# A change to a kernel

A Trainium2 kernel in raw Bass. Each change is traced through the code before it is run; then its result is given, and at the end why.

## The inputs

From the reference program:

~~~python
D_MODEL = 1024
BATCH = 1
SEQ = 1024
DEPTH = 2
DEC_BATCH = 8
DEC_SEQ = 8
PAST_LEN = 8192
PAGE_SIZE = 128
N_AB_LAYERS = (DEPTH + 1) // 2
N_CD_LAYERS = DEPTH // 2
D_A = D_MODEL // 2
CONV_A = 3
N_HEADS_B = 8
NOPE_DIM = 64
ROPE_DIM = 32
V_DIM = 64
Q_RANK = 384
KV_RANK = 256
ROPE_THETA = 10000.0
Q_BLOCK = 128
D_C = D_MODEL // 2
CONV_C = 31
D_D = D_MODEL // 2
G_D = 8
CHUNK = 128
D_FF = ((8 * D_MODEL // 3 + 255) // 256) * 256
D_IN_AB = 3 * D_A + Q_RANK + KV_RANK + ROPE_DIM
D_MIX_AB = D_A + N_HEADS_B * V_DIM
D_IN_CD = 2 * D_C + 2 * D_D
D_MIX_CD = D_C + D_D
EPS = 1e-6
NEG_INF = -1e30
SCALE_B = (NOPE_DIM + ROPE_DIM) ** -0.5
kernel_name = 'hybrid_shortconv_mla_conformer_gmlp_step'
~~~

The reference program's inputs, by name, type and shape:

~~~text
x_prompt: float32 [1, 1024, 1024]
x_sample: float32 [8, 8, 1024]
cache_ckv: float32 [1, 640, 128, 256]
cache_kpe: float32 [1, 640, 128, 32]
state_conv_a: float32 [1, 8, 2, 512]
state_conv_c: float32 [1, 8, 30, 512]
page_table: int32 [8, 64]
c_prompt: float32 [1, 1024]
c_sample: float32 [8, 1024]
w_mod: float32 [2, 1024, 6144]
b_mod: float32 [2, 6144]
norm_mix_pre: float32 [2, 1024]
norm_mix_post: float32 [2, 1024]
norm_ffn_pre: float32 [2, 1024]
norm_ffn_post: float32 [2, 1024]
w_in_ab: float32 [1, 1024, 2208]
conv_a_w: float32 [1, 3, 512]
q_norm: float32 [1, 384]
w_q_up: float32 [1, 384, 768]
kv_norm: float32 [1, 256]
w_kv_up: float32 [1, 256, 1024]
w_out_ab: float32 [1, 1024, 1024]
w_in_cd: float32 [1, 1024, 2048]
conv_c_w: float32 [1, 31, 512]
conv_c_b: float32 [1, 512]
ln_c_g: float32 [1, 512]
ln_c_b: float32 [1, 512]
ln_v_g: float32 [1, 512]
ln_v_b: float32 [1, 512]
w_spatial: float32 [1, 8, 128, 128]
b_spatial: float32 [1, 8, 128]
w_out_cd: float32 [1, 1024, 1024]
w_ffn_gate: float32 [2, 1024, 2816]
w_ffn_up: float32 [2, 1024, 2816]
w_ffn_down: float32 [2, 2816, 1024]
~~~

## The kernel

This version passes the check below. Parts that the changes do not touch are left out, as marked.

~~~python
from contextlib import ExitStack
import numpy as np
import concourse.bass as bass
from concourse import mybir
ALU = mybir.AluOpType
ACT = mybir.ActivationFunctionType
AX = mybir.AxisListType
F32 = mybir.dt.float32
F32R = mybir.dt.float32r
I32 = mybir.dt.int32
ds = bass.ds
P = 128
D = 1024
KD = D // P
NPR = 1024
NB, NT = 8, 8
NSA = NB * NT
T = NPR + NSA
Q = T // 4
DA = 512
KA = DA // P
NH, NOPE, ROPE, VD = 8, 64, 32, 64
QR, KR = 384, 256
# ... lines 24 to 54 left out
class Link:
    def __init__(self, eng, sem, base=0):
        self.eng, self.sem, self.base, self.n = eng, sem, base, 0
# ... lines 58 to 63 left out
class Core:
    def __init__(self, nc, a, o):
# ... lines 66 to 86 left out
        self.w_kv_up = a["w_kv_up"]
# ... lines 88 to 114 left out
class Stage(ExitStack):
    def __init__(self, nc):
        super().__init__()
        self.owned = []
        self.callback(self.clear, nc)
# ... lines 120 to 122 left out
def sems(nc, cm, *names):
    made = [nc.alloc_semaphore(f"{n}_{nc.next_id()}") for n in names]
    cm.owned += made
    return made
def tile(nc, cm, name, shape, dt=F32, side="left"):
# ... lines 128 to 132 left out
        ins = pe.matmul(c.ps[32 * q:32 * q + 32, bank, 0:Q], c.ones[:, 0:32], sq[:, q * Q:(q + 1) * Q],
                        start=start, stop=stop, skip_group_check=True)
# ... lines 135 to 137 left out
        ins = pe.matmul(c.ps[:, bank + q, 0:Q], c.first_rows[32 * q:32 * q + 32, :], packed[32 * q:32 * q + 32, :],
                        start=True, stop=True)
    return ins
class Stream:
    def __init__(self, c, cm, K, KM=P):
        nc = c.nc
        self.c, self.K = c, K
        self.raw = [tile(nc, cm, f"w_raw{u}", [P, K, KM]) for u in range(2)]
        self.w = [tile(nc, cm, f"w_split{u}", [P, 2, K, KM], F32R) for u in range(2)]
        self.loaded = sems(nc, cm, "w_loaded0", "w_loaded1")
        self.hi_done = sems(nc, cm, "w_hi0", "w_hi1")
        self.lo_done = sems(nc, cm, "w_lo0", "w_lo1")
        self.computed, self.emptied, self.passed = sems(nc, cm, "computed", "emptied", "passed")
    def set(self, u):
        return self.c.ps[:, 4 * u:4 * u + 4, 0:Q]
    def load(self, sp, u, turn, src, m=P):
        sp.wait_ge(self.lo_done[u], turn + 1)
        apart(sp, self.passed)
        sp.dma_start(self.raw[u][:, :, 0:m], src).then_inc(self.loaded[u], 16)
    def hi(self, act, u, turn, n, m=P):
        act.wait_ge(self.loaded[u], 16 * turn + 16)
        act.wait_ge(self.computed, n + 1)
        act.activation(self.w[u][:, 0, :, 0:m], self.raw[u][:, :, 0:m], ACT.Copy).then_inc(self.hi_done[u], 1)
# ... lines 161 to 172 left out
    def products(self, pe, u, turn, n, HS, m=P):
# ... lines 174 to 176 left out
def three_pass(pe, ps, bank, w, HS, K, col, m, k0=0, k1=None):
# ... lines 178 to 238 left out
def stage_tail(c, HS, l, w_out, spill, hid_spill, nxt, out, ring, split, w_ahead):
# ... lines 240 to 247 left out
    with Stage(nc) as cm:
        raw = ring[0]
# ... lines 250 to 288 left out
        down_hi, down_lo, downs, freed, y_set, f_squared, f_taken, turned, o_copied = sems(
# ... lines 290 to 415 left out
        def turn_out(pe, t):
# ... lines 417 to 430 left out
            ins.then_inc(turned, 1)
        def copy_out(eng, t):
            n = P if t < NTO - 1 else NSA
            eng.wait_ge(turned, t - EARLY + 1)
# ... lines 435 to 461 left out
        def _(sp):
            def early_load(t):
                u = early_raw[t]
                if t in early_wait:
                    sp.wait_ge(w_lo, early_wait[t])
                apart(sp, sp_passed)
                sp.dma_start(early_view[u].rearrange("p (k n) -> p k n", k=KD), early_src(t)).then_inc(w_in[u], 16)
            def load_parts(m):
# ... lines 470 to 473 left out
                for u in range(2):
                    if m == 0:
                        sp.wait_ge(w_lo, KD + 3 + u)
# ... lines 477 to 487 left out
            def load_down(t):
# ... lines 489 to 493 left out
                sp.dma_start(raw[t % 2][:, :], wd_d[DOWN_ROWS[t] * P:(DOWN_ROWS[t] + 1) * P, :]).then_inc(down_in[t % 2], 16)
# ... lines 495 to 503 left out
            def store_x(p, q):
# ... lines 505 to 512 left out
                sp.dma_start(spill[:, :, qs(q)], Y[:, :, qs(q)]).then_inc(x_stored, 16)
# ... lines 514 to 535 left out
            sp.dma_start(two(late_x(2)), spill[:, 4:6, qs(3)]).then_inc(late_in[0], 16)
            sp.wait_ge(y_added, 28)
            sp.dma_start(two(late_x(3)), spill[:, 6:8, qs(3)]).then_inc(late_in[1], 16)
# ... lines 539 to 568 left out
            if out:
                for r in range(2):
                    sp.dma_start(x_end[r][:, :, :], spill[:, KH * r:KH * r + KH, qs(3)]).then_inc(last_in[r], 16)
            for q in range(3):
# ... lines 573 to 577 left out
                if nxt and q == 2:
                    sp.wait_ge(a_lo, 2)
                    for i in range(2, 4):
                        sp.dma_start(two(last_x(i)), spill[:, 2 * i:2 * i + 2, qs(3)]).then_inc(last_in[i - 2], 16)
# ... lines 582 to 595 left out
        def _(pe):
            def product(n, t, q):
# ... lines 598 to 601 left out
                pe.wait_ge(w_lo, t + 1)
# ... lines 603 to 748 left out
        def _(act):
# ... lines 750 to 774 left out
            def square_x(p, q, i):
# ... lines 776 to 784 left out
                else:
# ... lines 786 to 790 left out
                    if p == 0 and m == 1:
                        act.wait_ge(w_lo, KD)
# ... lines 793 to 1042 left out
            def down_high(t):
# ... lines 1044 to 1060 left out
                act.activation(slots[DOWN_SLOT[t]][:, 0, :], raw[t % 2][:, :], ACT.Copy).then_inc(down_hi, 1)
# ... lines 1062 to 1156 left out
        def _(pool):
            def early_lo(t):
# ... lines 1159 to 1161 left out
                pool.tensor_tensor(w[:, 1, :], early_view[u], w[:, 0, :].bitcast(F32), ALU.subtract).then_inc(w_lo, 1)
# ... lines 1163 to 1191 left out
            def down_low(t):
                w = slots[DOWN_SLOT[t]]
                pool.wait_ge(down_hi, t + 1)
                pool.tensor_tensor(w[:, 1, :], raw[t % 2][:, :], w[:, 0, :].bitcast(F32), ALU.subtract).then_inc(down_lo, 1)
# ... lines 1196 to 1226 left out
            pool.sem_inc(w_lo, ready)
# ... lines 1228 to 1668 left out
        ins = pe.matmul(c.ps[CP * kk:CP * kk + CP, bank, :], c.cpad[:, k0 + kk, :], panel[:, kk, :], start=start, stop=stop,
                        skip_group_check=True)
# ... lines 1671 to 1673 left out
def stage_begin(c, X, spill, x_spilled):
    nc = c.nc
    with Stage(nc) as cm:
# ... lines 1677 to 1720 left out
        def _(sp):
# ... lines 1722 to 1742 left out
            sp.dma_start(spill[:, KS:KD, :], X[:, KS:KD, :]).then_inc(x_spilled, 16)
        @block.gpsimd
        def _(pool):
# ... lines 1746 to 1748 left out
            for u in range(2):
                pool.wait_ge(w_hi, u + 1)
                pool.tensor_tensor(c.w_front[u][:, 1, :], c.raw_front[u][:, :], c.w_front[u][:, 0, :].bitcast(F32),
                                   ALU.subtract).then_inc(w_lo, 1)
        @block.scalar
        def _(act):
# ... lines 1755 to 1782 left out
            for u in range(2):
                act.wait_ge(w_in[u], 16)
                act.activation(c.w_front[u][:, 0, :], c.raw_front[u][:, :], ACT.Copy).then_inc(w_hi, 1)
# ... lines 1786 to 1844 left out
        def _(dve):
# ... lines 1846 to 1876 left out
            for t in range(XT + 1):
                n = held(t)
                ins = dve.tensor_scalar(c.x_scale[0:n, t * P:t * P + n], c.ident[0:n, 0:n], r[0:n, t:t + 1], None, ALU.mult)
# ... lines 1880 to 1892 left out
FRONT = ([("cq", s) for s in range(3)] + [("ckv", s) for s in range(2)] + [("kpe", 0)]
         + [("gi", 0), ("xa", 0), ("gi", 1), ("xa", 1), ("go", 0), ("gi", 2), ("xa", 2), ("go", 1), ("gi", 3), ("xa", 3),
            ("go", 2), ("go", 3)])
def front_column(t):
    kind, s = FRONT[t]
# ... lines 1898 to 1904 stand in the diff
    QP = NPR - 3 * Q
    NFT = len(FRONT)
    NSL, NBK = 4, 5
    N = 4 * NFT
    NTL = NPR // P + 1
    units = [(t, q) for q in range(4) for t in range(NSL)] + [(t, q) for t in range(NSL, NFT) for q in range(4)]
    at = {u: n for n, u in enumerate(units)}
    by_act = [FRONT[t][0] not in ("xa", "go") for t, q in units]
    freed_count = [sum(b == by_act[n] for b in by_act[:n + 1]) for n in range(N)]
    p_at = sorted([4 * (i + 1) for i in range(N // 4)] + [42, 58])
# ... lines 1915 to 1917 left out
    token_at = {34 + 2 * t: t for t in range(NTL)}
    hi_after = {4: 12, 5: 13, 6: 14, 7: 15} | {t: 4 * t - 13 for t in range(8, NFT)}
    turn_at = {p + 1: i for i, p in enumerate(p_at)}
    half_at = {p_at[i - 1]: 2 * i for i in range(1, NPL)}
    load_at = {hi_after[t - 2]: t for t in range(6, NFT)}
    with Stage(nc) as cm:
        raw, w, rs = c.raw_front, c.w_front, c.x_scale
# ... lines 1925 to 1928 left out
        last = tile(nc, cm, "z_last", [P, KA, 18])
        last_t = tile(nc, cm, "z_last_t", [18, DA])
# ... lines 1931 to 1940 left out
        (w_hi, w_lo, h_made, h_hi, h_lo, s_step, computed, freed_act, freed_dve, squared, added, summed, rooted, inverse,
         normed, kpe_set, swapped, sin_set, rope_step, tok_turned, tok_copied, x_out, tables) = sems(
            nc, cm, "w_hi", "w_lo", "h_made", "h_hi", "h_lo", "s_step", "computed", "freed_act", "freed_dve", "squared",
            "added", "summed", "rooted", "inverse", "normed", "kpe_set", "swapped", "sin_set", "rope_step", "tok_turned",
            "tok_copied", "x_out", "tables")
        cm.owned.append(x_spilled)
        (p_half, p_copied, p_turned, p_summed, p_set, conv_step, last_set, last_turned, last_out, stored) = sems(
            nc, cm, "p_half", "p_copied", "p_turned", "p_summed", "p_set", "conv_step", "last_set", "last_turned",
            "last_out", "stored")
# ... lines 1950 to 1958 left out
        def square_slot(n):
            t, q = units[n]
            return 2 * q + t - 1 if n < 16 else 8 + q
        @block.sync
        def _(sp):
            def load(t):
                if t >= 4:
                    sp.wait_ge(w_lo, t - 3)
                sp.dma_start(raw[t % 2][:, :].rearrange("p (k n) -> p k n", k=KD), w_cols(w_d, front_column(t))
# ... lines 1968 to 1975 left out
            def store_tokens(t):
                sp.wait_ge(tok_copied, 2 * t + 2)
                if t < NTL - 1:
                    sp.dma_start(c.new_ckv_p[0, 0, t * P:(t + 1) * P, :], ct[t % 2][:, :]).then_inc(t_out[t % 2], 16)
                    sp.dma_start(c.new_kpe_p[0, 0, t * P:(t + 1) * P, :], kt[t % 2][:, :]).then_inc(t_out[t % 2], 16)
                else:
                    sp.dma_start(c.new_ckv_s[0].rearrange("b t r -> (b t) r"), ctok[:, :]).then_inc(t_out[t % 2], 16)
                    sp.dma_start(c.new_kpe_s[0].rearrange("b t r -> (b t) r"), kt[t % 2][0:NSA, :]).then_inc(t_out[t % 2], 16)
            sp.dma_start(tab[64:128, :], c.rope.rearrange("a r t -> (a r) t")).then_inc(tables, 16)
# ... lines 1985 to 1988 left out
            sp.dma_start(spill[:, 0:KS, :], X[:, 0:KS, :]).then_inc(x_out, 16)
            for n in range(N + 2):
                if n in half_at:
                    load_panel(half_at[n])
                if n in load_at:
                    load(load_at[n])
                if n in half_at:
# ... lines 1996 to 2001 stand in the diff
            sp.wait_ge(stored, 32)
            sp.wait_ge(x_out, 16)
            sp.wait_ge(t_out[0], 32 * 5)
            sp.wait_ge(t_out[1], 32 * 4)
        @block.tensor
        def _(pe):
            def product(n):
                t, q = units[n]
                if n >= NBK:
                    wait_free(pe, n - NBK)
                if t >= 2:
                    pe.wait_ge(w_lo, t - 1)
# ... lines 2014 to 2030 left out
            def swap(q):
# ... lines 2032 to 2036 left out
                pe.matmul(c.ps[64:96, 5, 0:Q], c.swap, kq[64:96, qs(q)], start=True, stop=True).then_inc(swapped, 1)
            def turn_tokens(t):
                n = P if t < NTL - 1 else NSA
# ... lines 2040 to 2042 left out
                else:
                    pe.wait_ge(tok_copied, 2 * t)
                for k in range(2):
                    pe.transpose(c.ps[0:n, 5, k * P:(k + 1) * P], ckv[:, k, t * P:t * P + n], c.ident)
                pe.transpose(c.ps[0:n, 5, 2 * P:2 * P + ROPE], kq[64:96, t * P:t * P + n],
                             c.ident[64:96, 64:96]).then_inc(tok_turned, 1)
# ... lines 2049 to 2054 left out
            def turn_panel(i):
# ... lines 2056 to 2058 left out
                for m in range(MW // P):
                    ins = pe.transpose(c.ps[:, 7, m * P:(m + 1) * P], c.mod_tok[:, m * P:(m + 1) * P], c.ident)
                ins.then_inc(p_turned, 1)
            for n in range(N + 2):
                if n in sum_at:
                    sum_squares(sum_at[n])
                if n in swap_at:
                    swap(swap_at[n])
                if n in token_at:
# ... lines 2068 to 2082 stand in the diff
                act.wait_ge(h_made, k + 1)
                act.activation(HS[:, 0, k, 0:Q], hr[k % 4], ACT.Identity, bias=c.mod[:, M_SHM + k, 0:1]).then_inc(h_hi, 1)
            def high(q, k):
                n = Q if q < 3 else QP
# ... lines 2087 to 2090 left out
            def to_hi(t):
# ... lines 2092 to 2094 left out
                act.activation(w[t % NSL][:, 0, :], raw[t % 2][:, :], ACT.Copy).then_inc(w_hi, 1)
            def empty(n):
                t, q = units[n]
                kind, s = FRONT[t]
                act.wait_ge(computed, n + 1)
                if kind in ("cq", "ckv"):
                    width = QR if kind == "cq" else KR
                    if s == 0:
                        dst = ss[kind == "ckv"][:, qs(q)]
# ... lines 2104 to 2111 left out
                    dst = (cq if kind == "cq" else ckv)[:, s, qs(q)]
                    act.activation(dst, bank(n), ACT.Copy).then_inc(freed_act, 1)
                elif kind == "kpe":
                    act.activation(kq[64:96, qs(q)], bank(n)[96:128], ACT.Copy).then_inc(kpe_set, 1)
# ... lines 2116 to 2131 left out
            def copy_tokens(t):
# ... lines 2133 to 2137 left out
                act.activation(dst, c.ps[0:n, 5, 0:KR], ACT.Copy).then_inc(tok_copied, 1)
                act.activation(kt[t % 2][0:n, :], c.ps[0:n, 5, KR:KR + ROPE], ACT.Copy).then_inc(tok_copied, 1)
# ... lines 2140 to 2143 left out
            act.wait_ge(x_spilled, 16)
# ... lines 2145 to 2165 left out
        def _(pool):
# ... lines 2167 to 2171 left out
            def to_lo(t):
                pool.wait_ge(w_hi, t - 1)
                pool.tensor_tensor(w[t % NSL][:, 1, :], raw[t % 2][:, :], w[t % NSL][:, 0, :].bitcast(F32), ALU.subtract
                                   ).then_inc(w_lo, 1)
            def add(n):
                t, q = units[n]
                m = square_slot(n)
                pool.wait_ge(squared, sum(FRONT[u][0] in ("cq", "ckv") for u, _ in units[:n + 1]))
# ... lines 2180 to 2196 left out
        def _(dve):
# ... lines 2198 to 2243 left out
            def conv(j):
                step = Link(dve, conv_step, STEPS * j)
                yj = ya[:, j, :]
# ... lines 2247 to 2253 left out
                dve.tensor_copy(last[:, j, 0:2], z[:, NPR - 2:NPR])
                step(dve.tensor_copy(last[:, j, 2:18].rearrange("p (b k) -> p b k", k=2), zs[:, :, 8:10]))
                dve.sem_inc(last_set, 1)
# ... lines 2257 to 2263 left out
            def empty(n):
                t, q = units[n]
# ... lines 2266 to 2272 left out
                else:
                    dve.wait_ge(conv_step, STEPS * s + STEPS)
                    dve.tensor_tensor(ya[:, s, qs(q)], bank(n), ya[:, s, qs(q)], ALU.mult).then_inc(freed_dve, 1)
# ... lines 2276 to 2282 left out
            for n in range(N + 2):
                if n < 12:
                    t, q = units[n]
                    make(q + 1, 2 * t)
# ... lines 2287 to 2292 stand in the diff
                    invert(sum_at[n])
                if n in swap_at:
                    q = swap_at[n]
                    dve.wait_ge(swapped, q + 1)
                    if q == 0:
                        dve.wait_ge(normed, 2)
                    dve.tensor_tensor(rs[64:96, qs(q)], c.ps[64:96, 5, 0:Q], tab[96:128, qs(q)], ALU.mult).then_inc(sin_set, 1)
                if n in (24, 25):
                    norm(ckv, n - 24, R_KVN, 1)
                if n in (26, 28, 30):
                    norm(cq, (n - 26) // 2, R_QN, 0)
                if n == 31:
                    dve.wait_ge(kpe_set, 4)
                    rope(dve.tensor_tensor(kq[64:96, :], kq[64:96, :], tab[64:96, :], ALU.mult))
                    dve.wait_ge(sin_set, 4)
                    rope(dve.tensor_tensor(kq[64:96, :], kq[64:96, :], rs[64:96, :], ALU.add))
                for j in range(KA):
                    if n == at[NSL + 2 + FRONT[NSL + 2:].index(("xa", j)), 3] + 1:
                        if j == 0:
                            dve.wait_ge(normed, 5)
                        conv(j)
                if n < N and not by_act[n]:
                    empty(n)
# ... lines 2316 to 2331 stand in the diff
        m = NG // NQK * G4 * ROPE
        self.later_kpe = self.queries[:, 4 * n:4 * n + m].rearrange("p (a d) -> p a d", a=NG // NQK)
        self.q_rows = tile(nc, cm, "q_rows0", [P, KR // 32 + 1, 2, NH * NT])
        self.keys = tile(nc, cm, "k_all", [P, NH * NPR])
        self.own_m = tile(nc, cm, "own_max", [P, NPAIR])
        self.own_b = tile(nc, cm, "own_bias", [P, NPAIR])
        self.sums = tile(nc, cm, "sum_all", [P, NPAIR])
        self.units_in = [nc.alloc_semaphore(f"pages_in{u}") for u in range(2)]
        self.kpe_in = nc.alloc_semaphore("first_kpe_in")
# ... lines 2341 to 2347 stand in the diff
        self.kT = self.keys[:, n:m].rearrange("p (s e j r) -> p s e j r", s=4, e=2, j=G4)
        self.later_rows = self.keys[:, m:m + (KR // 32 + 1) * 2 * NH * NT].rearrange("p (n e r) -> p n e r", e=2, r=NH * NT)
    def gather_pages(self, pool, c, out, h, e, done):
        i, n = h // NUNIT, NROWK // NUNIT
        blocks = c.cache_ckv[0].rearrange("n (h k) r -> (n h) (k r)", h=2 * NROWK)
        for s in range(n):
            j = h % NUNIT * n + s
            pool.indirect_dma_start(out[:, s * ROWK:(s + 1) * ROWK, :].rearrange("p j r -> p (j r)"), None, blocks,
                                    bass.IndirectOffsetOnAxis(c.ckv_rows[:, 2 * i + e, j:j + 1], 0)).then_inc(done, 16)
    def gather_kpe(self, pool, c, out, v, e, done):
        i, q = v // NQK, v % NQK
        blocks = c.cache_kpe[0].rearrange("n (h k) r -> (n h) (k r)", h=2 * NQK)
        pool.indirect_dma_start(out.rearrange("p a d -> p (a d)"), None, blocks,
                                bass.IndirectOffsetOnAxis(c.kpe_rows[:, 2 * i + e, q:q + 1], 0)).then_inc(done, 16)
    def turn_pages(self, dve, g, e, src):
        return dve.transpose(self.cT[g // 2 % 2][:, g % 2, e, :, :].rearrange("p j r -> p (j r)"), src.rearrange("p j r -> p (j r)"))
    def turn_kpe(self, dve, g, e, src):
        return dve.transpose(self.kT[:, g % 4, e, :, :].rearrange("p j r -> p (j r)"), src[e][:, g % (NG // NQK), :])
# ... lines 2366 to 2369 left out
def stage_attention(c, cq, ckv, kq, tab, yb, qlat, qpe, first):
# ... lines 2371 to 2374 left out
    with Stage(nc) as cm:
# ... lines 2376 to 2378 left out
        work = tile(nc, cm, "work", [P, 7 * NPR])
        st = [tile(nc, cm, f"softmax{u}", [P, 4]) for u in range(4)]
        q_sin = [work[:, u * T:(u + 1) * T] for u in range(2)]
        wq = work[:, 3 * NPR:3 * NPR + 3 * NH * P].rearrange("p (k h n) -> p k h n", k=3, h=NH)
# ... lines 2383 to 2402 stand in the diff
            return u // 2 % NQ
        def pieces(u):
            n = (blk(u) + 1) * P
            return [(a, min(a + 512, n)) for a in range(0, n, 512)]
        first_piece = [0]
        for u in range(NU):
# ... lines 2409 to 2419 stand in the diff
                load_rows(sp, first.q_rows, qlat, slice(0, 2), a, first.q_in)
            sp.wait_ge(qpe_set, 4)
            sp.dma_start(first.q_rows[:, KR // 32, :, :], qpe[:, 0:2, :, :].rearrange("p b h t -> p b (h t)")
# ... lines 2423 to 2440 stand in the diff
                pe.wait_ge(v_act, i + 1)
                pe.wait_ge(v_dve, i + 1)
# ... lines 2443 to 2449 stand in the diff
            pe.wait_ge(swap_set, 2)
            for h in range(NH):
                if h < 2:
                    pe.wait_ge(k_act, 2 * h + 2)
                    pe.wait_ge(k_dve, 2 * h + 2)
                else:
                    pe.wait_ge(q_act, h - 1)
                    pe.wait_ge(q_cos_set, h - 1)
                for k in range(3):
                    for q in range(4):
                        ins = pe.matmul(c.ps[:, 4 * (h % 2) + q, 0:Q], wq[:, k, h, :], cq[:, k, q * Q:(q + 1) * Q],
                                        start=(k == 0), stop=(k == 2))
                ins.then_inc(q_made, 1)
            def scores(u):
                h, b = head(u), blk(u)
                if u < 2:
                    pe.wait_ge(q_act, NH - 1)
# ... lines 2467 to 2469 left out
                if b == 0:
                    pe.wait_ge(q_roped, h + 1)
                    pe.wait_ge(pe_set, h + 1)
                for lo, hi in pieces(u):
                    ins = pe.matmul(sc[u % 2][:, lo:hi], qa[0:QH, h, b * P:(b + 1) * P], ka[0:QH, h, lo:hi],
                                    start=True, stop=True)
                ins.then_inc(scored, 1)
            def latents():
                pe.wait_ge(q_act, NH)
                pe.wait_ge(q_cos_set, NH)
                for k in range(2):
                    for h in range(NH):
                        ins = pe.matmul(c.ps[:, 4 + k, h * NSA:(h + 1) * NSA], wukT[h][:, k * P:(k + 1) * P],
                                        qa[0:NOPE, h, NPR:T], start=True, stop=True)
                ins.then_inc(lat_made, 1)
            def turn(u):
                pe.wait_ge(normed, u + 1)
                for j, (lo, hi) in enumerate(pieces(u)):
# ... lines 2488 to 2492 left out
                    for a in range(lo, hi, P):
                        ins = pe.transpose(c.ps[:, 4 + p % 2, a - lo:a - lo + P], pr[u % 3][:, a:a + P], c.ident)
                    ins.then_inc(turned, 1)
# ... lines 2496 to 2535 left out
        def _(act):
            for t in range(0, NQ, 2):
                act.wait_ge(v_made, t + 1)
                act.activation(va[:, t, :], c.ps[:, t, :], ACT.Copy).then_inc(v_act, 1)
            for i in range(NH // 2):
                act.wait_ge(k_made, i + 1)
                act.activation(ka[0:NOPE, 2 * i, :].rearrange("p (a n) -> p a n", a=2), c.ps[0:NOPE, 2 * i:2 * i + 2, :],
                               ACT.Copy).then_inc(k_act, 1)
            for h in range(NH):
                act.wait_ge(q_made, h + 1)
                act.activation(quads(qa[0:NOPE, h, :]), c.ps[0:NOPE, 4 * (h % 2):4 * (h % 2) + 4, 0:Q], ACT.Copy
                               ).then_inc(q_act, 1)
            def exp(u):
# ... lines 2549 to 2552 left out
                if u >= 3:
                    act.wait_ge(turned, first_piece[u - 2])
                act.activation(pr[u % 3][:, 0:n], sc[u % 2][:, 0:n], ACT.Exp, bias=st[u % 4][:, 1:2], scale=SCALE,
                               accum_out=st[u % 4][:, 2:3]).then_inc(exped, 1)
            def copy_turned(u):
                if u >= 4:
                    act.wait_ge(valued, (u - 4) // 2 + 1)
                for j, (lo, hi) in enumerate(pieces(u)):
                    p = first_piece[u] + j
                    act.wait_ge(turned, p + 1)
# ... lines 2563 to 2581 left out
        def _(dve):
            dve.wait_ge(wq_in, 48)
            r = ROPE // 2
            for j in range(2):
                dve.tensor_copy(wq[:, :, :, QH + j * r:QH + (j + 1) * r],
                                wq[:, :, :, QH - (j + 1) * r:QH - j * r]).then_inc(swap_set, 1)
            for i in range(4):
                dve.wait_ge(w_turned, i + 1)
                dve.tensor_copy((tab, kq)[i // 2][0:NOPE, i % 2 * 512:i % 2 * 512 + 512], c.ps[0:NOPE, 4 + i, :]
                                ).then_inc(w_copied, 1)
            for t in range(1, NQ, 2):
                dve.wait_ge(v_made, t + 1)
                dve.tensor_copy(va[:, t, :], c.ps[:, t, :]).then_inc(v_dve, 1)
            for i in range(NH // 2):
                dve.wait_ge(k_made, i + 1)
                dve.tensor_copy(ka[0:NOPE, 2 * i + 1, :].rearrange("p (a n) -> p a n", a=2),
                                c.ps[NOPE:P, 2 * i:2 * i + 2, :]).then_inc(k_dve, 1)
            for h in range(NH):
                dve.wait_ge(q_made, h + 1)
# ... lines 2601 to 2605 left out
                dve.tensor_tensor(quads(qa[64:96, h, :]), q[64:96], quads(tab[64:96, :]), ALU.mult).then_inc(q_cos_set, 1)
            def maxes(u):
# ... lines 2608 to 2616 left out
                dve.tensor_reduce(s[:, 0:1], sc[u % 2][:, 0:n], AX.X, ALU.max).then_inc(peaked, 1)
# ... lines 2618 to 2639 left out
            dve.wait_ge(first.kpe_in, 32)
            for g in range(2):
                if g == 0:
                    dve.wait_ge(first.units_in[0], PAGES_IN)
                for e in range(2):
                    ins = first.turn_pages(dve, g, e, first.units[0][e][:, G4 * g:G4 * g + G4, :])
                ins.then_inc(first.turned, 1)
                for e in range(2):
                    ins = first.turn_kpe(dve, g, e, [first.kpe[:, 0, :, :], first.kpe[:, 1, :, :]])
                ins.then_inc(first.kturned, 1)
        @block.gpsimd
        def _(pool):
            for h in range(NH):
                pool.tensor_copy(ka[64:96, h, :], kq[64:96, 0:NPR]).then_inc(pe_set, 1)
            pool.wait_ge(pe_set, NH)
# ... lines 2655 to 2657 left out
            pool.wait_ge(first.kpe_in, 32)
            pool.wait_ge(first.units_in[0], PAGES_IN // 2)
# ... lines 2660 to 2668 left out
            pool.wait_ge(k_made, NH // 2)
# ... lines 2670 to 2678 left out
def stage_paged(c, ckv, ctok, qlat, qpe, yb, ring, w_next, first):
# ... lines 2680 to 2687 left out
    with Stage(nc) as cm:
        last = tile(nc, cm, "pages_ckv1", [P, 2, 2 * G4, KR])
        spare = nc.alloc_sbuf_tensor_at(f"pages_ckv2_{nc.next_id()}", [P, 2, 2 * G4, KR], F32, offset=c.ring_at + 4 * 4 * KD * P)
        units = first.units + [[t[:, e, :, :] for e in range(2)] for t in (last, spare)]
# ... lines 2692 to 2706 left out
        w_hi, w_lo = sems(nc, cm, "w_hi", "w_lo")
        p_in = first.units_in + sems(nc, cm, *[f"ckv_in{u}" for u in range(2, NSETS)])
        k_in = [first.kpe_in] + sems(nc, cm, "kpe_in1")
        q_in = [first.q_in] + sems(nc, cm, "q_in1")
        turned, kturned = first.turned, first.kturned
# ... lines 2712 to 2730 left out
        def _(sp):
            def rows(i):
# ... lines 2733 to 2737 left out
                sp.dma_start(q9[u][:, NCH, :, :], qpe[:, e, :, :].rearrange("p b h t -> p b (h t)")).then_inc(q_in[u], 16)
# ... lines 2739 to 2742 left out
            sp.dma_start(wkv, c.w_kv_up[0].rearrange("(k p) n -> p k n", p=P)).then_inc(wkv_in, 16)
# ... lines 2744 to 2747 left out
        def _(pool):
            for h in range(2, H):
# ... lines 2750 to 2757 left out
                for v, e in (((1, 0), (1, 1)) if h == 2 else (((h + 1) // 2, (h + 1) % 2),)):
                    if v < NPAIR * NQK:
                        if v >= 2:
                            pool.wait_ge(kturned, (v - 1) * (NG // NQK))
                        first.gather_kpe(pool, c, pk[v % 2][e], v, e, k_in[v % 2])
            for t in range(2):
                pool.wait_ge(w_hi, t + 1)
                pool.tensor_tensor(ring[1][:, t, 1, :], ring[0][t][:, :], ring[1][:, t, 0, :].bitcast(F32), ALU.subtract
                                   ).then_inc(w_lo, 1)
        @block.tensor
        def _(pe):
            def scores(h):
                i, u = h // NH_, h % 2
                pe.wait_ge(q_in[i % 2], 272 * (i // 2) + 272)
                pe.wait_ge(turned, 2 * h + 2)
                if h >= 1:
                    pe.wait_ge(exped, h)
                for n in range(NCH + 1):
                    if n == MID and h >= 1:
                        turn_p(h - 1)
                    if n == NCH:
                        pe.wait_ge(kturned, 2 * h + 2)
# ... lines 2780 to 2878 left out
        def _(dve):
            def turn(g):
# ... lines 2881 to 2888 left out
                ins.then_inc(turned, 1)
# ... lines 2890 to 2892 left out
                ins.then_inc(kturned, 1)
# ... lines 2894 to 2955 left out
NTL = NPR // P + 1
TOKENS = [NTL - 1] + list(range(NTL - 1))
CD_UNITS = ([(kind, 0, q) for q in range(4) for kind in ("g", "a")]
# ... lines 2959 to 2962 left out
TAPS_P = (10, 11, 12, 13)
TAPS_V = tuple(CONVC - n for n in TAPS_P)
def stage_cd(c, HS, ring, w_next):
# ... lines 2966 to 2969 left out
    N = len(CD_UNITS)
# ... lines 2971 to 2987 left out
    raw, wall = ring
# ... lines 2989 to 3010 left out
    def products_by(n):
        if n < 16:
            return max(0, min(2 * TAPS_P[0], 2 * (n - 4)))
        last = len(products) - 2 * TAPS_P[3]
# ... lines 3015 to 3029 left out
    with Stage(nc) as cm:
# ... lines 3031 to 3038 left out
        last = tile(nc, cm, "glu_last", [P, KA, H0 + NSA])
        last_t = tile(nc, cm, "glu_last_t", [H0 + NSA, DA])
# ... lines 3041 to 3051 left out
        (w_hi, w_lo, computed, freed_act, freed_dve, conv_step, prod_made, pool_added, y_set, zs_set, last_set, windowed,
         s_reduced, sp_in, w_turned, w_masked, rep_made, rep_set, bias_set) = sems(
# ... lines 3054 to 3056 left out
        (v_stats, v_aggr, v_root, v_inv, v_norm, vs_step, stored, v_stored, last_turned, last_out, y_stored, cleared) = sems(
# ... lines 3058 to 3090 left out
        def _(sp):
            def load(t):
                if t >= 2:
                    sp.wait_ge(w_lo, t - 1)
# ... lines 3095 to 3099 left out
                sp.dma_start(raw[t % 2][:, :].rearrange("p (k n) -> p k n", k=KD), src).then_inc(w_in[t % 2], 16)
# ... lines 3101 to 3116 left out
            sp.wait_ge(last_out, 1)
            sp.dma_start(c.new_c_p[0, 0], last_t[0:H0, :]).then_inc(stored, 16)
            for b in range(NB):
                sp.dma_start(c.new_c_s[0, b, H0 - NT:H0, :], last_t[H0 + b * NT:H0 + (b + 1) * NT, :]).then_inc(stored, 16)
# ... lines 3121 to 3125 left out
        def _(pe):
            def weights(slot, half, k):
                return wall[:, slot, half, k * P:(k + 1) * P]
            def columns(n):
                kind, j, q = CD_UNITS[n]
                t = CD_TILES.index((kind, j))
                pe.wait_ge(w_lo, t + 1)
# ... lines 3133 to 3137 left out
            def tokens(n):
                t = CD_UNITS[n][1]
                r = rows[t]
                pe.wait_ge(w_lo, 3 * KA)
# ... lines 3142 to 3159 left out
            def turn_spatial(h):
# ... lines 3161 to 3165 left out
                ins.then_inc(w_turned, 1)
# ... lines 3167 to 3177 left out
            def turn_last():
                pe.wait_ge(last_set, KA)
# ... lines 3180 to 3182 left out
                ins.then_inc(last_turned, 1)
# ... lines 3184 to 3192 left out
            def first_tokens():
                wait_free(pe, NV - NBK)
                wait_free(pe, NV + 1 - NBK)
                pe.wait_ge(w_lo, 3 * KA - 1)
                token_half(NV, 1)
                token_half(NV + 1, 1)
                pe.wait_ge(w_lo, 3 * KA)
                token_half(NV, 0).then_inc(computed, 1)
                token_half(NV + 1, 0).then_inc(computed, 1)
            def mean(i):
# ... lines 3203 to 3207 left out
                if i == 0:
                    pe.wait_ge(last_out, 1)
# ... lines 3210 to 3253 left out
        def _(act):
            def to_hi(t):
# ... lines 3256 to 3258 left out
                act.activation(wall[:, slot(t), 0, :], raw[t % 2][:, :], ACT.Copy).then_inc(w_hi, 1)
# ... lines 3260 to 3273 left out
            def history(j):
# ... lines 3275 to 3279 left out
                act.activation(last[:, j, :], z[j][:, NPR - H0:T], ACT.Copy).then_inc(last_set, 1)
# ... lines 3281 to 3298 left out
            def normalise(i):
# ... lines 3300 to 3302 left out
                if t in (0, 1):
                    act.wait_ge(w_turned, 2)
# ... lines 3305 to 3412 left out
        def _(pool):
            def to_lo(t):
                pool.wait_ge(w_hi, t + 1)
                pool.tensor_tensor(wall[:, slot(t), 1, :], raw[t % 2][:, :], wall[:, slot(t), 0, :].bitcast(F32), ALU.subtract
                                   ).then_inc(w_lo, 1)
# ... lines 3418 to 3448 left out
            pool.sem_inc(w_lo, 2)
# ... lines 3450 to 3480 left out
        def _(dve):
# ... lines 3482 to 3531 left out
            def sample_rows():
                dve.wait_ge(v_norm, 1)
                dve.wait_ge(sp_in, 16 * (GD + 3))
                dve.tensor_tensor(vs, vn[0:NSA, NTL - 1, :], gb[:, 0, :], ALU.mult).then_inc(vs_step, 1)
                dve.wait_ge(vs_step, 1)
                dve.tensor_tensor(vs, vs, gb[:, 1, :], ALU.add).then_inc(vs_step, 1)
            def mask(h):
                dve.wait_ge(w_turned, h + 1)
# ... lines 3540 to 3555 left out
            def spatial(n):
                t = CD_UNITS[n][1]
                dve.wait_ge(computed, n + 1)
                if n == NS:
                    dve.wait_ge(y_set, 3)
                    dve.wait_ge(last_set, KA)
# ... lines 3562 to 3620 left out
            for n in range(N):
# ... lines 3622 to 3647 left out
                if n == LAST_OUT_AT:
                    dve.wait_ge(last_turned, 1)
                    dve.tensor_copy(last_t[:, :], c.ps[0:H0 + NSA, 5, 0:DA]).then_inc(last_out, 1)
# ... lines 3651 to 3670 left out
def build(nc, a, o):
    c = Core(nc, a, o)
    c.n_phys = a["cache_ckv"].shape[1]
    spill = nc.dram_tensor("x_spill", (P, KD, T), F32).ap()
    hid_spill = nc.dram_tensor("hid_spill", (2, P, 2, 2 * NFG, 2 * Q), F32).ap()
    with ExitStack() as cm:
        c.ps = cm.enter_context(nc.psum_tensor("ps", [P, 8, 512], F32))
# ... lines 3678 to 3688 left out
        c.raw_front = [tile(nc, cm, f"w_raw{u}", [P, KD * P]) for u in range(NRAW)]
        c.raw_at = nc.sbuf_base - 4 * NRAW * KD * P
        c.ident = c.cst[:, C_ID:C_ID + P]
# ... lines 3692 to 3699 left out
        ya = c.Y[:, 0:KA, :]
        cq = c.Y[:, KA:KA + 3, :]
        kq = c.Y[:, KA + 3, :]
        with ExitStack() as sc:
            ckv = tile(nc, sc, "ckv", [P, 2, T])
            ctok = tile(nc, sc, "ckv_tok_s", [NSA, KR])
            tables = ExitStack()
            with ExitStack() as fr:
                c.cpad = tile(nc, fr, "c_t", [P, KD, CP])
                c.x_scale = tile(nc, fr, "x_scale", [P, T])
# ... lines 3710 to 3723 stand in the diff
            c.ring_at = nc.sbuf_top
            stage_paged(c, ckv, ctok, qlat, qpe, yb, ring, c.w_out_ab[0], first)
        HS = tile(nc, cm, "HS", [P, 2, KD, T], F32R, side="right")
        ahead = [w_cols(c.w_in_cd[0], CD_COLUMN[kind] + P * j) for kind, j in CD_TILES[0:2]]
        stage_tail(c, HS, 0, c.w_out_ab[0], spill, hid_spill, (1, M_SCM, M_SHM), False, ring, True, ahead)
        stage_cd(c, HS, ring, c.w_out_cd[0])
        stage_tail(c, HS, 1, c.w_out_cd[0], spill, hid_spill, None, True, ring, False, None)
# ... lines 3731 to 3757 left out
OUTS = [("y_prompt", (1, NPR, D)), ("y_sample", (NB, NT, D)), ("new_a_p", (1, 1, CONVA - 1, DA)),
        ("new_ckv_p", (1, 1, NPR, KR)), ("new_kpe_p", (1, 1, NPR, ROPE)), ("new_c_p", (1, 1, CONVC - 1, DA)),
        ("new_a_s", (1, NB, CONVA - 1, DA)), ("new_ckv_s", (1, NB, NT, KR)), ("new_kpe_s", (1, NB, NT, ROPE)),
        ("new_c_s", (1, NB, CONVC - 1, DA)), ("new_v_s", (1, NB, NT, DA))]
# ... lines 3762 to 3775 left out
~~~

## The check

Each version is built for the chip and then run in the instruction-level simulator with its race detector on. The run must end, and the outputs must be finite and agree with the reference within bounds. A version can fail by a data race, a semaphore race, a deadlock, NaN or inf, wrong values, a read of memory that it has not written, or a refusal by the build. The simulator fills memory that was never written with NaN and refuses most reads of bytes that still belong to an earlier tile. The race detector takes semaphore waits and drains, with what follows from them, as order. Queue order serves between TensorE's matmuls and transposes, except in the row-tile case below; on another engine it does not order a compute instruction's write after an earlier compute instruction's read, whatever the distance. It also counts as data races, when nothing orders them, two engines on one PSUM bank and 32-partition quadrant, reads included; two matmuls from different row tiles of one tiling mode into one bank and quadrant; and two Pool instructions in which different Q7 cores both read or both write the same 16 partitions, the cores being counted from each operand's start partition. A wait on an engine's compute instruction covers its earlier compute instructions. Most reads of SBUF or PSUM bytes last written under another tensor's name are refused, padding included.

## Change 1, to the kernel above

~~~diff
--- before.py
+++ after.py
@@ -1898,7 +1898,7 @@
     if kind == "kpe":
         return DIN_AB - P
     return {"cq": 3 * DA, "ckv": 3 * DA + QR, "go": 0, "gi": DA, "xa": 2 * DA}[kind] + s * P
-def stage_front(c, HS, ya, cq, ckv, kq, tab, ctok, spill, x_spilled):
+def stage_front(c, HS, ya, cq, ckv, kq, tab, ctok, spill, x_spilled, kv_in):
     nc = c.nc
     X = c.Y
     w_d = c.w_in_ab[0]
@@ -1996,6 +1996,9 @@
                     load_panel(half_at[n] + 1)
                 if n in token_at:
                     store_tokens(token_at[n])
+            for k in range(2):
+                sp.wait_ge(w_lo, NFT - 3 + k)
+                sp.dma_start(raw[k][:, :], c.w_kv_up[0, k * P:(k + 1) * P, :]).then_inc(kv_in, 16)
             sp.wait_ge(last_out, 1)
             sp.dma_start(c.new_a_p[0, 0], last_t[0:2, :]).then_inc(stored, 16)
             sp.dma_start(c.new_a_s[0].rearrange("b k d -> (b k) d"), last_t[2:18, :]).then_inc(stored, 16)
@@ -2068,15 +2071,16 @@
                     turn_tokens(token_at[n])
                 if n in turn_at:
                     turn_panel(turn_at[n])
+                if n == N:
+                    pe.wait_ge(last_set, KA)
+                    pe.wait_ge(tok_copied, 2 * NTL)
+                    for k in range(KA):
+                        ins = pe.transpose(c.ps[0:18, 5, k * P:(k + 1) * P], last[:, k, :], c.ident)
+                    ins.then_inc(last_turned, 1)
                 if n in p_at:
                     panel(p_at.index(n))
                 if n < N:
                     product(n)
-            pe.wait_ge(last_set, KA)
-            pe.wait_ge(tok_copied, 2 * NTL)
-            for k in range(KA):
-                ins = pe.transpose(c.ps[0:18, 5, k * P:(k + 1) * P], last[:, k, :], c.ident)
-            ins.then_inc(last_turned, 1)
         @block.scalar
         def _(act):
             def first_high(k):
@@ -2287,6 +2291,9 @@
                     make(q + 1, 2 * t + 1)
                 if n == 11:
                     make_samples()
+                if n == N + 1:
+                    dve.wait_ge(last_turned, 1)
+                    dve.tensor_copy(last_t[:, :], c.ps[0:18, 5, 0:DA]).then_inc(last_out, 1)
                 if n in turn_at:
                     reduce_panel(turn_at[n])
                 if n in sum_at:
@@ -2316,16 +2323,15 @@
             dve.wait_ge(p_set, NPL)
             scale_parts(dve, c, 0, (M_GM, M_SCF, M_GF))
             scale_parts(dve, c, 1, (M_SCM, M_GM, M_SCF, M_GF))
-            dve.wait_ge(last_turned, 1)
-            dve.tensor_copy(last_t[:, :], c.ps[0:18, 5, 0:DA]).then_inc(last_out, 1)
 class FirstPages:
-    def __init__(self, c, cm):
+    def __init__(self, c, cm, kv_in):
         nc = c.nc
+        self.kv_in = kv_in
         n = 2 * G4 * KR
         self.second = tile(nc, cm, "pages_ckv0", [P, 2 * G4, KR])
         raw = nc.alloc_sbuf_tensor_at(f"pages_first_{nc.next_id()}", [P, 2 * G4, KR], F32, offset=c.raw_at)
         self.queries = tile(nc, cm, "q_all", [P, NH * T])
-        self.units = [[raw[:, :, :], self.second[:, :, :]]]
+        self.units = [[self.second[:, :, :], raw[:, :, :]]]
         self.units += [[self.queries[:, (2 * u + e) * n:(2 * u + e + 1) * n].rearrange("p (j r) -> p j r", r=KR) for e in range(2)]
                        for u in range(2)]
         self.kpe = tile(nc, cm, "pages_kpe0", [P, 2, NG // NQK, G4 * ROPE])
@@ -2341,7 +2347,7 @@
         self.q_in = nc.alloc_semaphore("first_q_in")
         self.turned = nc.alloc_semaphore("pages_turned")
         self.kturned = nc.alloc_semaphore("kpe_turned")
-        self.sems = [*self.units_in, self.kpe_in, self.q_in, self.turned, self.kturned]
+        self.sems = [*self.units_in, self.kpe_in, self.q_in, self.turned, self.kturned, kv_in]
         n = 2 * 2 * G4 * KR
         self.cT = [self.keys[:, 0:n].rearrange("p (s e j r) -> p s e j r", s=2, e=2, j=G4)]
         m = n + 4 * 2 * G4 * ROPE
@@ -2383,20 +2389,19 @@
         pr = [work[:, u * NPR:(u + 1) * NPR] for u in range(3)]
         pt = [work[:, (3 + u) * NPR:(4 + u) * NPR] for u in range(4)]
         wukT = [(tab, kq)[h // 4][0:NOPE, h % 4 * KR:(h % 4 + 1) * KR] for h in range(NH)]
-        (kv_in, wq_in, swap_set, w_turned, w_copied, v_made, v_act, v_dve, k_made, k_act, k_dve, pe_set, q_made, q_act,
+        (wq_in, swap_set, w_turned, w_copied, v_made, v_act, v_dve, k_made, k_act, k_dve, pe_set, q_made, q_act,
          q_sin_set, q_cos_set, q_roped, lat_made, lat_copied, qpe_set) = sems(
-            nc, cm, "kv_in", "wq_in", "swap_set", "w_turned", "w_copied", "v_made", "v_act", "v_dve", "k_made", "k_act",
+            nc, cm, "wq_in", "swap_set", "w_turned", "w_copied", "v_made", "v_act", "v_dve", "k_made", "k_act",
             "k_dve", "pe_set", "q_made", "q_act", "q_sin_set", "q_cos_set", "q_roped", "lat_made", "lat_copied", "qpe_set")
         (scored, masked, peaked, biased, exped, inverted, normed, turned, t_copied, valued, v_copied) = sems(
             nc, cm, "scored", "masked", "peaked", "biased", "exped", "inverted", "normed", "turned", "t_copied", "valued",
             "v_copied")
         block = cm.enter_context(nc.Block())
         sc = [c.ps[:, 2 * u:2 * u + 2, :].rearrange("p a n -> p (a n)") for u in range(2)]
-        wkv_all = first.second[:, :, :].rearrange("p (k j) r -> p k (j r)", k=2)
         own = c.ps[:, 0, 0:NPAIR * NSA]
         own_p = ckv[:, 0, 0:NPAIR * NSA].rearrange("p (i n) -> p i n", i=NPAIR)
         own_scored, own_step, own_exped = sems(nc, cm, "own_scored", "own_step", "own_exped")
-        heads = wkv_all.rearrange("p k (h n) -> p k h n", n=P)
+        heads = [t[:, :].rearrange("p (h n) -> p h n", n=P) for t in c.raw_front]
         def head(u):
             return 2 * (u // (2 * NQ)) + u % 2
         def blk(u):
@@ -2409,11 +2414,9 @@
             first_piece.append(first_piece[-1] + len(pieces(u)))
         @block.sync
         def _(sp):
-            sp.dma_start(wkv_all, c.w_kv_up[0].rearrange("(k p) n -> p k n", p=P)).then_inc(kv_in, 16)
             for k in range(3):
                 sp.dma_start(wq[:, k, :, 0:QH], c.w_q_up[0, k * P:(k + 1) * P, :].rearrange("p (h n) -> p h n", n=QH)
                              ).then_inc(wq_in, 16)
-            sp.wait_ge(kv_in, 16)
             sp.wait_ge(wq_in, 48)
             sp.wait_ge(lat_copied, 2)
             for a in range(4):
@@ -2423,18 +2426,18 @@
                          ).then_inc(first.q_in, 16)
         @block.tensor
         def _(pe):
-            pe.wait_ge(kv_in, 16)
+            pe.wait_ge(first.kv_in, 32)
             for h in range(NH):
                 for k in range(2):
                     ins = pe.transpose(c.ps[0:NOPE, 4 + h // 2, (h % 2) * KR + k * P:(h % 2) * KR + (k + 1) * P],
-                                       heads[:, k, h, 0:NOPE], c.ident)
+                                       heads[k][:, h, 0:NOPE], c.ident)
                 if h % 2:
                     ins.then_inc(w_turned, 1)
             for t in range(NQ):
                 if t >= 4:
                     pe.wait_ge(w_copied, t - 3)
                 for k in range(2):
-                    ins = pe.matmul(c.ps[:, t, :], ckv[:, k, t * P:(t + 1) * P], heads[:, k, :, NOPE:P],
+                    ins = pe.matmul(c.ps[:, t, :], ckv[:, k, t * P:(t + 1) * P], heads[k][:, :, NOPE:P],
                                     start=(k == 0), stop=(k == 1))
                 ins.then_inc(v_made, 1)
             for i in range(NH // 2):
@@ -2443,7 +2446,7 @@
                 for k in range(2):
                     for q in range(2):
                         for e in range(2):
-                            ins = pe.matmul(c.ps[64 * e:64 * e + 64, 2 * i + q, :], heads[:, k, 2 * i + e, 0:NOPE],
+                            ins = pe.matmul(c.ps[64 * e:64 * e + 64, 2 * i + q, :], heads[k][:, 2 * i + e, 0:NOPE],
                                             ckv[:, k, q * 512:(q + 1) * 512], start=(k == 0), stop=(k == 1))
                 ins.then_inc(k_made, 1)
             pe.wait_ge(wq_in, 48)
@@ -3710,14 +3713,15 @@
                 c.mod_tok = tile(nc, fr, "mod_tok", [P, MW])
                 c.w_front = [tile(nc, fr, f"w_split{u}", [P, 2, KD * P], F32R) for u in range(4)]
                 x_spilled = nc.alloc_semaphore("x_spilled")
+                kv_in = nc.alloc_semaphore("kv_in")
                 stage_begin(c, c.Y, spill, x_spilled)
                 tab = tile(nc, tables, "rope", [P, T], side="right")
                 HS = tile(nc, fr, "HS_in", [P, 2, KD, T], F32R, side="right")
-                stage_front(c, HS, ya, cq, ckv, kq, tab, ctok, spill, x_spilled)
+                stage_front(c, HS, ya, cq, ckv, kq, tab, ctok, spill, x_spilled, kv_in)
             yb = c.Y[:, KA:KD, :]
             qlat = tile(nc, sc, "q_lat", [P, 2, NB, NH, NT])
             qpe = tile(nc, sc, "q_pe", [P, NB, NH, NT])
-            first = FirstPages(c, sc)
+            first = FirstPages(c, sc, kv_in)
             stage_attention(c, cq, ckv, kq, tab, yb, qlat, qpe, first)
             tables.close()
             ring = (c.raw_front, tile(nc, cm, "w_ring", [P, 4, 2, KD * P], F32R, side="right"))
~~~

### Trace

1. Hunks in order.
- `stage_front` takes `kv_in`. Its sync queue adds two DMAs of `w_kv_up` rows into `raw[0]` and `raw[1]`, behind `w_lo`.
- The `last` transposes (PSUM bank 5; `last_set`, `tok_copied`, `last_turned`) move into the TensorE loop at `n == N`.
- The `last_t` copy (`last_out`) moves into the VectorE loop at `n == N + 1`.
- `FirstPages` keeps `kv_in`, swaps `units[0]` to `[second, raw]` and adds `kv_in` to `self.sems`.
- `stage_attention` drops its own `kv_in`, `wkv_all`, the load and one sync wait. `heads` now views `c.raw_front`, and TensorE waits for 32.
- `build` allocates and passes `kv_in`.

2. Constants. `FRONT` has 3 + 2 + 1 + 12 = 18 entries, so NFT = 18, N = 72 and NTL = 9. `p_at` is 4, 8, ..., 72 plus 42 and 58, 20 entries. `turn_at` keys are p + 1, the last being 73. `token_at` keys are 34 to 50. The loops run n = 0 to 73.

3. Do the new loads overwrite `raw[k]` while it is still read?
- `to_lo(t)` waits `w_hi >= t - 1`, and `product` waits `w_lo >= t - 1` for t >= 2. So `w_lo = t - 1` marks `to_lo(t)` as done.
- This agrees with `load(t)`, which waits `t - 3`, that is `to_lo(t - 2)`, the earlier user of the same `raw[t % 2]`.
- For k = 0 the new wait is 15, which is `to_lo(16)`, the last reader of `raw[0]`. For k = 1 it is 16, which is `to_lo(17)`, the last reader of `raw[1]`.
- `to_hi(t)` reads the same buffer, and `to_lo(t)` waits on it through `w_hi`, so both readers precede each DMA.
- The final count of 16 is reachable, because `product` for t = 17 waits on the same value.

4. Shapes and legality. `raw[k]` is [128, KD·P] = [128, 1024] fp32. A row of `w_kv_up` holds 8 · (64 + 64) = 1024 values, and KR = 256 gives two blocks of 128 rows. The DMA is a plain fp32 copy from the sync queue. `heads[k]` is [128, 8, 128]. The old view `(k p) n -> p k n` put row k·128 + p at `[p, k]`, and the new load puts the same row at `raw[k][p]`. The three rewritten operands select the same elements. The list `heads` is indexed only at k = 0 and 1.

5. `kv_in`. Two DMAs add 16 each, and the single wait is `pe.wait_ge(first.kv_in, 32)`. The Trainium skill's "DMA: Bandwidth & Descriptors" warns that a partial count on a shared semaphore proves nothing. The full 32 needs both transfers landed, so the wait is sound. `kv_in` is not put in `cm.owned` of `stage_front`, so that stage's `clear` does not touch it while the DMAs are in flight. It goes into `first.sems`, and the line that clears those is left out. The removed `sp.wait_ge(kv_in, 16)` preceded only `load_rows` and the `q_rows` DMA, which do not read the weights. It is also implied: `lat_copied` follows `latents`, which TensorE issues after its own `kv_in` wait.

6. The bytes at `c.raw_at`. `pages_first` is [128, 2·G4, 256] placed at `c.raw_at`, over `raw_front`.
- The old view `wkv_all` of `second`, the same shape, held 2 · 1024 values, so the alias is 8 KiB per partition and covers `raw[0]` and `raw[1]`.
- Before the change, `units[0][0]` was the alias, free from the start, and `units[0][1]` was `second`, which held the weights.
- The Pool queue has `pool.wait_ge(first.units_in[0], PAGES_IN // 2)` early, so one half of unit 0 is gathered first. It also has `pool.wait_ge(k_made, NH // 2)` later.
- `k_made` reaches 4 after the last matmul that reads `heads`. That matmul follows the transposes and value matmuls in TensorE order.
- After the swap, index 0 is `second`, now free, and index 1 is the alias over the weights. The index that held the weights still holds them.
- The gather calls are left out. The printed `k_made` wait covers every weight read for whatever follows it.
- On names, `heads` reads `w_raw0` and `w_raw1`, last written under those names by the new DMAs. Making the alias writes nothing.

7. Can the moved transposes hang at n = 72?
- They wait `last_set >= 4`. `conv(j)` runs at `at[t, 3] + 1`, and `("xa", 3)` is t = 15, so `at` = 16 + 11·4 + 3 = 63 and `conv(3)` runs at n = 64.
- VectorE up to `conv(3)` needs products up to 63 and panel turns up to 61, all issued before TensorE's n = 72.
- `tok_copied >= 18` follows `turn_tokens(8)` at n = 50.
- All 72 products were issued by n = 71, so the move passes only `panel(19)` at 72 and `turn_panel(19)` at 73. Neither wait needs those two.

8. Bank 5.
- The transposes write `c.ps[0:18, 5, ...]`, quadrant 0. The earlier reader is `copy_tokens`, closed by `tok_copied >= 18`. The `swap` results lie on partitions 64 to 95 and were read before `rope` at n = 31.
- With NBK = 5 the products cycle over five banks, `swap` and tokens use bank 5, and `turn_panel` writes bank 7.
- The new neighbours are `panel(19)` and `turn_panel(19)`. The bank of `panel` is in left-out lines.
- A panel in bank 5 is hard to fit. Panels at n = 36 to 48 run among `turn_tokens` at 34 to 50, which fills columns 0 to 287 of bank 5 on all partitions, while the printed panel matmul writes a whole bank row `c.ps[..., bank, :]`.
- Row tiles: the transposes read `last[:, k, :]` on 128 partitions, so no second row tile is involved.

9. The moved copy at n = 73.
- It waits `last_turned >= 1`, incremented on the fourth transpose. TensorE reaches n = 72 needing only VectorE work from n ≤ 71 (`wait_free(66)`, earlier panel reductions), so no cycle forms.
- While it reads bank 5, TensorE may write the panel bank or bank 7, which differ from 5 by step 8.
- Its neighbours `empty(71)` and `reduce_panel(19)` do not touch `last_t` in the printed lines.
- The stores still wait `last_out >= 1`.
- The `last_turned` wait used to come after `scale_parts`, so moving it earlier uncovers nothing.

10. Sync order. The new `w_lo` waits come after the loop's last load, `load(17)` at `hi_after[15]` = 47, and after `load_panel` at `p_at[18]` = 68. Nothing that `to_lo(17)` needs is queued behind them.

11. Weighing. The load waits, counts, shapes and names all agree, and no space is added. The riskiest access is the page gather into `pages_first` over the weights, which `pool.wait_ge(k_made, NH // 2)` closes given the swap of `units[0]`. Second is the overwrite of `raw[k]`, closed by `sp.wait_ge(w_lo, NFT - 3 + k)`. The remaining doubt lies in the left-out gather indices and panel bank. The forecast is a pass.

Verdict before the run: it passes the check (chance of passing: 82 in 100).

### Result

The version passed the check. It also gave the right result on a Trainium2 chip.

## Why change 1 passed

A near version read memory that it had not written, or went out of bounds:

~~~text
RuntimeError: Attempt to read data for sbuf tensor pages_first_3960_3961 (id: 60) accessed memory that's potentially conflicting with
  - w_raw0_59 (line 128, 
~~~

From that version to this one:

~~~diff
--- before.py
+++ after.py
@@ -2333,5 +2333,4 @@
         self.queries = tile(nc, cm, "q_all", [P, NH * T])
         self.units = [[self.second[:, :, :], raw[:, :, :]]]
-        self.raw = raw
         self.units += [[self.queries[:, (2 * u + e) * n:(2 * u + e + 1) * n].rearrange("p (j r) -> p j r", r=KR) for e in range(2)]
                        for u in range(2)]
@@ -2400,9 +2399,8 @@
         block = cm.enter_context(nc.Block())
         sc = [c.ps[:, 2 * u:2 * u + 2, :].rearrange("p a n -> p (a n)") for u in range(2)]
-        wkv_all = first.raw[:, :, :].rearrange("p (k j) r -> p k (j r)", k=2)
         own = c.ps[:, 0, 0:NPAIR * NSA]
         own_p = ckv[:, 0, 0:NPAIR * NSA].rearrange("p (i n) -> p i n", i=NPAIR)
         own_scored, own_step, own_exped = sems(nc, cm, "own_scored", "own_step", "own_exped")
-        heads = wkv_all.rearrange("p k (h n) -> p k h n", n=P)
+        heads = [t[:, :].rearrange("p (h n) -> p h n", n=P) for t in c.raw_front]
         def head(u):
             return 2 * (u // (2 * NQ)) + u % 2
@@ -2433,5 +2431,5 @@
                 for k in range(2):
                     ins = pe.transpose(c.ps[0:NOPE, 4 + h // 2, (h % 2) * KR + k * P:(h % 2) * KR + (k + 1) * P],
-                                       heads[:, k, h, 0:NOPE], c.ident)
+                                       heads[k][:, h, 0:NOPE], c.ident)
                 if h % 2:
                     ins.then_inc(w_turned, 1)
@@ -2440,5 +2438,5 @@
                     pe.wait_ge(w_copied, t - 3)
                 for k in range(2):
-                    ins = pe.matmul(c.ps[:, t, :], ckv[:, k, t * P:(t + 1) * P], heads[:, k, :, NOPE:P],
+                    ins = pe.matmul(c.ps[:, t, :], ckv[:, k, t * P:(t + 1) * P], heads[k][:, :, NOPE:P],
                                     start=(k == 0), stop=(k == 1))
                 ins.then_inc(v_made, 1)
@@ -2449,5 +2447,5 @@
                     for q in range(2):
                         for e in range(2):
-                            ins = pe.matmul(c.ps[64 * e:64 * e + 64, 2 * i + q, :], heads[:, k, 2 * i + e, 0:NOPE],
+                            ins = pe.matmul(c.ps[64 * e:64 * e + 64, 2 * i + q, :], heads[k][:, 2 * i + e, 0:NOPE],
                                             ckv[:, k, q * 512:(q + 1) * 512], start=(k == 0), stop=(k == 1))
                 ins.then_inc(k_made, 1)
~~~

The change loads the two row blocks of `w_kv_up` into `raw[k]`, the tiles of `c.raw_front`, at the end of `stage_front`. `FirstPages` places a second tensor, `pages_first`, at `offset=c.raw_at`, over the same bytes. The weights can therefore be named in two ways, and only one is accepted.

The deciding rule comes from the check: most reads of bytes last written under another tensor's name are refused. The line that keeps it right is `heads = [t[:, :].rearrange("p (h n) -> p h n", n=P) for t in c.raw_front]`, which reads under the names that the DMAs wrote.

The near version built `wkv_all` from `first.raw`, the alias, and took `heads` from it. Its message names that pair: a read of `pages_first_3960_3961` conflicting with `w_raw0_59`. The reading instruction is not named; it likely stands behind `pe.wait_ge(first.kv_in, 32)`. The addresses and that wait are the same in both versions, so the refusal concerns the name, not the order. The near version on a chip: not run.

Order is kept by three waits. `sp.wait_ge(w_lo, NFT - 3 + k)`, 15 and 16, follows the last readers of `raw[0]` and `raw[1]`. The wait for 32 covers both loads. The swap of `units[0]` keeps the weights at index 1, whose gather likely follows `pool.wait_ge(k_made, NH // 2)`; the gather calls are left out.

The trace in hindsight. Step 6 decided it: it checked that `heads` reads `w_raw0` and `w_raw1`, the names that the new DMAs wrote, which is the point where the near version failed. Step 11 ranked the page gather first and did not list the name among the risks. Step 5 rested on the left-out line that clears `first.sems`, step 6 on the left-out gather calls, step 8 on the left-out bank of `panel`, which step 9 took as shown. The pass settles these doubts for the check: no semaphore race on `kv_in`, no race on the alias, no conflict in bank 5.

To carry over. When a load moves into a buffer that another tensor overlays through `alloc_sbuf_tensor_at`, check that every view of the loaded data is taken from the tensor that the DMA wrote, not from the overlay. Check also that the overlay's first writer waits for the last read of that data.
